# A change to a kernel

A Trainium2 kernel in raw Bass for eight cores. Each change is traced through the code before it is run; then its result is given, and at the end why.

## The inputs

From the reference program:

~~~python
D_MODEL = 1024
BATCH = 1
SEQ = 1024
DEPTH = 1
N_MEM = 256
MLSTM_HEADS = 4
MLSTM_HEAD_DIM = D_MODEL // 8
SB_HEADS = 4
SB_HEAD_DIM = D_MODEL // 16
MEM_HEADS = 4
MEM_HEAD_DIM = D_MODEL // 16
D_MLSTM = MLSTM_HEADS * MLSTM_HEAD_DIM
D_SB = SB_HEADS * SB_HEAD_DIM
D_MEMX = MEM_HEADS * MEM_HEAD_DIM
D_MIX = D_MLSTM + D_SB + D_MEMX
CONV_WIDTH = 4
CHUNK = 128
Q_BLOCK = 128
EPS = 1e-6
SPLIT_SIZES = (D_MLSTM,) * 5 + (MLSTM_HEADS, MLSTM_HEADS) + (D_SB,) * 4 + (D_MEMX,) * 2
D_IN = sum(SPLIT_SIZES)
kernel_name = "hybrid_mlstm_stickbreak_memxattn_layer"
_drawn_inputs = setup_inputs
def setup_inputs(seed: int = 0) -> dict:
    key = jax.random.key(seed)
    ks = jax.random.split(key, 16)
    f32 = jnp.float32
    nrm = lambda k, s: jax.random.normal(k, s, f32)
    return {
        "x": nrm(ks[0], (BATCH, SEQ, D_MODEL)),
        "mem": nrm(ks[1], (BATCH, N_MEM, D_MODEL)),
        "g_pre": 1.0 + 0.05 * nrm(ks[2], (D_MODEL,)),
        "w_in": nrm(ks[3], (D_MODEL, D_IN)) * D_MODEL ** -0.5,
        "conv_w": nrm(ks[4], (CONV_WIDTH, 2 * D_MLSTM)) * CONV_WIDTH ** -0.5,
        "conv_b": 0.01 * nrm(ks[5], (2 * D_MLSTM,)),
        "i_bias": 0.1 * nrm(ks[6], (MLSTM_HEADS,)),
        "f_bias": jnp.linspace(3.0, 6.0, MLSTM_HEADS, dtype=f32) + 0.1 * nrm(ks[7], (MLSTM_HEADS,)),
        "g_mlstm_head": 1.0 + 0.05 * nrm(ks[8], (D_MLSTM,)),
        "g_sb_head": 1.0 + 0.05 * nrm(ks[9], (D_SB,)),
        "g_mem_head": 1.0 + 0.05 * nrm(ks[10], (D_MEMX,)),
        "g_mem": 1.0 + 0.05 * nrm(ks[11], (D_MODEL,)),
        "w_mem_kv": nrm(ks[12], (D_MODEL, 2 * D_MEMX)) * D_MODEL ** -0.5,
        "w_out": nrm(ks[13], (D_MIX, D_MODEL)) * D_MIX ** -0.5,
        "g_post": 1.0 + 0.05 * nrm(ks[14], (D_MODEL,)),
    }
def setup_inputs(seed=0):
    import zlib
    import numpy as np
    out = dict(_drawn_inputs(seed))
    spreads = {}
    factors = {'conv_b': 21.575,
     'i_bias': 200.0,
     'g_mlstm_head': 15.199,
     'g_sb_head': 4.649,
     'g_mem_head': 4.639,
     'g_mem': 3.259}
    for name, (base, spread) in spreads.items():
        noise = np.random.default_rng([zlib.crc32(name.encode()), seed]).standard_normal(out[name].shape)
        drawn = base * np.exp(spread * noise) if base else spread * noise
        out[name] = __import__('jax').numpy.asarray(drawn.astype(out[name].dtype))
    for name, factor in factors.items():
        out[name] = (out[name] * factor).astype(out[name].dtype)
    return out
~~~

## The kernel

This version passes the check below. Parts that the changes do not touch are left out, as marked.

~~~python
from contextlib import ExitStack
import concourse.bass as bass
from concourse import mybir
ALU = mybir.AluOpType
ACT = mybir.ActivationFunctionType
AX_X = mybir.AxisListType.X
F32 = mybir.dt.float32
F32R = mybir.dt.float32r
BF16 = mybir.dt.bfloat16
NCORES = 8
P = 128
S = 1024
D = 1024
KT = D // P
NT = S // P
OWN = NT - 1
PRIOR = S - P
HALF = 512
NM = 256
H = 4
DH = 128
DA = 64
CW = 4
VW = DH + 1
# ... lines 25 to 31 left out
PW = 256
GW = 2 * H
VSW = PW + GW
HOME = {"k_s": "S0", "mem_k": "S1", "mem_v": "S2", "v_s": "T", "k_m0": "S1", "q_s": "S2", "q_c": "S0", "q_m0": "S2",
        "v_m0": "S0", "k_m1": "S1", "q_m1": "S2", "z_c": "K", "z_s": "T", "v_m1": "S0", "o_m0": "S2", "z_m0": "K",
        "o_m1": "T", "z_m1": "S1", "out2": "S2", "out3": "K", "out0": "H0", "out1": "H1"}
PANELS = list(HOME)
PANEL_COL = {"k_s": C_KS, "q_s": C_QS, "q_c": C_QC, "k_m0": C_KM, "k_m1": C_KM + PW, "q_m0": C_QM, "q_m1": C_QM + PW,
             "z_s": C_ZS, "z_c": C_ZC, "v_m0": C_VM, "v_m1": C_VM + PW, "o_m0": C_OM, "o_m1": C_OM + PW,
             "z_m0": C_ZM, "z_m1": C_ZM + PW}
IN_PANELS = list(PANEL_COL)
# ... lines 43 to 64 stand in the diff
LOW = 2 * KT
WEIGHTS_STAY = [(0, i, k) for k in range(KT) for i in range(2)] + [(1, 0, k) for k in range(KT)]
WEIGHTS_MOVE = [(i, 0, k) for k in range(KT) for i in range(2)] + [(0, 1, k) for k in range(KT)]
# ... lines 68 to 70 left out
def hybrid_block(nc, x, x_t, gate_in, mem, mem_t, params, w_in, w_vs, w_mem, w_out, g_post, out):
    with ExitStack() as ctx:
        def sem(name):
            return ctx.enter_context(nc.semaphore(name))
        at = {"next": -(-nc.sbuf_base // 64) * 64}
        size = {F32: 4, F32R: 4, BF16: 2}
        def region(nbytes):
            base = at["next"]
            at["next"] = base + -(-nbytes // 64) * 64
            assert at["next"] <= nc.sbuf_top, (at["next"], nc.sbuf_top)
# ... lines 81 to 113 left out
        def w_part(name, i):
            home = home_of(name)
            if home[0] == "H":
                n = int(home[1])
                return ht[:, i, :, PW * n:PW * n + PW]
            return (w_hi_of, w_lo_of)[i][home][:, :, :]
        def w_raw(name):
            home = home_of(name)
            if home[0] == "H":
                n = int(home[1])
                return x_raw[:, :, PW * n:PW * n + PW]
            return w_raw_of[home][:, :, :]
        mt = place(again(r_kst), "mt", [P, 2, KT, NM], F32R)
        m_raw = place(again(r_kst, KT * NM * 4), "m_raw", [P, KT, NM])
        k_stack = place(again(r_kst), "k_stack", [P, H, S], F32R)
# ... lines 129 to 133 left out
        k_s = place(again(r_k, 2 * S * 4), "k_s", [P, 2, S])
        ks_low = place(again(r_k, 2 * S * 4), "ks_low", [P, 2, S], F32R)
        q = again(r_k)
        yt_sc = [place(q, f"yt_sc_{part}", [P, H, P], F32R) for part in ("hi", "lo")]
# ... lines 138 to 141 left out
        v_s = place(again(r_v[1]), "v_s", [P, NT, H * DA])
# ... lines 143 to 146 left out
        rs_bc = place(again(r_bc), "rs_bc", [P, S])
# ... lines 148 to 154 left out
        k_c = place(r_c, "k_c", [P, 2, NM])
        v_c = place(r_c, "v_c", [P, 2, H * DA])
# ... lines 157 to 167 left out
        rm_bc = place(q, "rm_bc", [P, NM])
# ... lines 169 to 178 left out
        q_c = place(q, "q_c", [P, 2, P])
# ... lines 180 to 192 left out
        ident = place(r_c, "ident", [P, P])
# ... lines 194 to 203 left out
        rsx = place(r_c, "rsx", [P, NT + 2])
# ... lines 205 to 214 left out
        ps = ctx.enter_context(nc.psum_tensor("ps", [P, 8 * HALF], F32))
        def bank(b, n=HALF, off=0, parts=P):
            return ps[0:parts, b * HALF + off:b * HALF + off + n]
        s_par, s_gate, s_end, s_result, s_mt, s_mem = (sem(n) for n in (
            "s_par", "s_gate", "s_end", "s_result", "s_mt", "s_mem"))
        s_ks = [sem(f"s_ks{i}") for i in range(KT // 2)]
        s_xt = [sem(f"s_xt{i}") for i in range(KT)]
        s_x = [sem(f"s_x{i}") for i in range(3)]
        s_raw = {home: sem(f"s_raw_{home}") for home in ("S0", "S1", "S2", "T", "K", "H0", "H1", "H2")}
        ident_ready, consts_ready, warm_ready = sem("ident_ready"), sem("consts_ready"), sem("warm_ready")
        ks_hi, ks_lo, hi_done, lo_done, m_hi, m_lo = (sem(n) for n in (
            "ks_hi", "ks_lo", "hi_done", "lo_done", "m_hi", "m_lo"))
        sq_act, sq_dve, means_ready, factors_ready, bc_done, bc_ready = (sem(n) for n in (
            "sq_act", "sq_dve", "means_ready", "factors_ready", "bc_done", "bc_ready"))
        norms_ready = sem("norms_ready")
        kc_copied, ks_copied, kc_scaled, ks_scaled, ks_high, ks_lowed = (sem(n) for n in (
# ... lines 231 to 237 stand in the diff
            "fabs_ready", "fsoft", "lf_ready", "sums_done", "gm_ready", "gmt_done", "mrow_ready"))
        ct_done, cols_log, cols_ready, dm_masked, d_ready = (sem(n) for n in (
            "ct_done", "cols_log", "cols_ready", "dm_masked", "d_ready"))
        mem_scores_done, mx_ready, p_ready = sem("mem_scores_done"), sem("mx_ready"), sem("p_ready")
        p_turned, pct_ready, mem_sums_done = (sem(n) for n in ("p_turned", "pct_ready", "mem_sums_done"))
        z_done, k_ready, b_ready, a_ready, t_done, t_copied, av_done, os_ready = (sem(n) for n in (
            "z_done", "k_ready", "b_ready", "a_ready", "t_done", "t_copied", "av_done", "os_ready"))
        cv_scaled, cv_first, cv_sum, cv_sig, cv_out = (sem(n) for n in (
            "cv_scaled", "cv_first", "cv_sum", "cv_sig", "cv_out"))
        zsc_sig, y_sc = sem("zsc_sig"), sem("y_sc")
        ones_set = sem("ones_set")
        v_ready = [sem(f"v_ready{p}") for p in range(2)]
        kt_done, kw_ready, kv_done = sem("kt_done"), sem("kw_ready"), sem("kv_done")
        st_done, sd_ready, n_done, ns_first, cst_ready, inter_done, ns_done = (sem(n) for n in (
            "st_done", "sd_ready", "n_done", "ns_first", "cst_ready", "inter_done", "ns_done"))
        oz_sig, z_gated, g_done, y_m = (sem(n) for n in ("oz_sig", "z_gated", "g_done", "y_m"))
        yt_done, yt_high, yt_low = sem("yt_done"), sem("yt_high"), sem("yt_low")
        out_squared, res_ready = sem("out_squared"), sem("res_ready")
        self_act, self_dve, self_pool = sem("self_act"), sem("self_dve"), sem("self_pool")
        class Chain:
            def __init__(self, eng, s):
                self.eng, self.s, self.n = eng, s, 0
            def __call__(self, ins):
                ins.then_inc(self.s, 1)
# ... lines 262 to 271 left out
        def head_part(t, h):
            return t[DA * (h % 2):DA * (h % 2) + DA]
# ... lines 274 to 280 left out
        def _(sp):
# ... lines 282 to 284 left out
            def panel(name, after=()):
# ... lines 286 to 292 left out
                sp.dma_start(w_raw(name), src).then_inc(s_raw[HOME[name]], 16)
            for n in range(KT // 2):
                ks = slice(2 * n, 2 * n + 2)
                sp.dma_start(x_raw[:, ks, 0:HALF], x_t[0][:, ks, :]).then_inc(s_xt[n], 16)
            fetched.append("k_s")
            for n in range(KT // 2):
                ks = slice(2 * n, 2 * n + 2)
                sp.dma_start(x_raw[:, ks, HALF:S], x_t[1][:, ks, :]).then_inc(s_xt[KT // 2 + n], 16)
# ... lines 301 to 315 left out
            for h in range(H):
                sp.wait_ge(ks_lowed, h + 1)
                sp.dma_start(head_part(k_stack, h + 1)[:, h, :].bitcast(F32),
                             head_part(ks_low, h)[:, h // 2, :].bitcast(F32)).then_inc(ks_moved[h], 16)
# ... lines 320 to 348 left out
        def _(pool):
            chain = Chain(pool, self_pool)
            chain(pool.memset(ident[:, :], 0.0))
            pool.affine_select(out=ident[:, :], in_=ident[:, :], compare_op=ALU.not_equal, fill=1.0, base=0,
# ... lines 353 to 364 left out
            pool.affine_select(out=tri[:, 1, :], in_=tri[:, 1, :], compare_op=ALU.is_ge, fill=0.0, base=0,
                               pattern=[[1, P]], channel_multiplier=-1)
            pool.affine_select(out=maskb[:, :], in_=maskb[:, :], compare_op=ALU.is_gt, fill=NEG, base=0,
# ... lines 368 to 423 stand in the diff
                    pe.wait_ge(*release_of(before[-1]))
                return BANK[name]
            def product(dst, stat, move, passes, panel, first=0, end=3 * KT):
                for n in range(first, end):
                    i, j, k = passes[n]
                    if n == 0 and panel != "k_s":
                        wait_high(panel)
                    if n == LOW and panel != "k_s":
# ... lines 432 to 434 left out
            def features(name, panel, a, tok, first=0, end=3 * KT, src=htp):
                if first == 0:
                    open_group(name)
                last = product(bank(BANK[name], tok.stop - tok.start),
# ... lines 439 to 443 left out
            def tokens(name, panels, t, src=htp):
                open_group(name)
                for a, panel in enumerate(panels):
                    n = VSW if panel == "v_s" else PW
                    last = product(bank(BANK[name], n, PW * a), lambda i, k: src[i][:, k, P * t:P * t + P],
                                   lambda j, k: w_part(panel, j)[:, k, 0:n], WEIGHTS_MOVE, panel)
                last.then_inc(pj_done, 1)
# ... lines 451 to 461 left out
            for half in range(2):
                tok = slice(HALF * half, HALF * half + HALF)
                for n in range(KT // 2):
# ... lines 465 to 470 left out
                    if n:
                        if half == 0:
                            pe.wait_ge(ks_lo, n)
                        for a in range(2):
                            features(f"k_s{half}{a}", "k_s", a, tok, LOW + 2 * n - 2, LOW + 2 * n)
                if half == 0:
                    pe.wait_ge(ks_lo, KT // 2)
                for a in range(2):
                    features(f"k_s{half}{a}", "k_s", a, tok, LOW + KT - 2)
            pe.wait_ge(m_lo, KT)
            for n in range(2):
                features(f"mem_k{n}", "mem_k", n, slice(0, NM), src=mtp)
            for t in range(2):
                tokens(f"mem_v{t}", ("mem_v",), t, mtp)
            for t in range(NT):
                tokens(f"v_s{t}", ("v_s",), t)
# ... lines 487 to 494 stand in the diff
                pe.wait_ge(consts_ready, 1)
                pe.matmul(bank(7, OWN * H, H), tri[:, 0, :], lf[:, 0:OWN, :], start=True, stop=False,
                          skip_group_check=True)
                pe.matmul(bank(7, OWN * H), ones[:, :], lf_behind[:, :, :], start=False, stop=False,
                          skip_group_check=True)
                pe.matmul(bank(7, H, NT * H), tri[:, 1, :], lf[:, OWN, :], start=False, stop=True,
                          skip_group_check=True).then_inc(sums_done, 1)
            def key_part(a, half, part):
                features(f"k_m{a}{half}", f"k_m{a // 2}", a % 2, slice(HALF * half, HALF * half + HALF), KT * part,
                         KT * part + KT)
            def queries_turned():
                pe.wait_ge(qt_ready, 1)
                pe.wait_ge(bc_ready, 2)
                for m in range(2):
                    pe.transpose(bank(4, P, P * m), sq[:, P * m:P * m + P], ident[:, :])
                for h in range(H):
                    last = pe.transpose(bank(5, P, P * h), q_twice[:, h, :, :].rearrange("p a e -> p (a e)"),
                                        ident[:, :])
                last.then_inc(qt_done, 1)
            def maxima_turned():
                pe.wait_ge(gm_ready, 1)
                pe.transpose(bank(7, P, 0, H), gm[:, :], ident[:, :])
                pe.transpose(bank(7, P, P, H), la[:, OWN, :], ident[:, :]).then_inc(gmt_done, 1)
# ... lines 518 to 524 left out
            def sb_scores(h):
                if h == 0:
                    pe.wait_ge(p_ready, 1)
                else:
                    pe.wait_ge(k_ready, h)
                    pe.wait_ge(b_ready, h)
                pe.wait_ge(ks_high, h + 1)
                pe.wait_ge(ks_moved[h], 16)
                k = k_stack[:, h, :]
                for n in range(2):
                    keys = slice(HALF * n, HALF * n + HALF)
                    pe.matmul(bank(4 + n), q_hi[:, h, :], k[:, keys], start=True, stop=False)
                    pe.matmul(bank(4 + n), head_part(qs_lo, h)[:, h, :], head_part(k, h)[:, keys], start=False,
                              stop=(n == 0))
                pe.matmul(bank(5, P, HALF - P), identb[:, :], maskb[:, :], start=False, stop=True).then_inc(z_done, 1)
# ... lines 540 to 569 left out
            def mem_scores():
                pe.wait_ge(q_ready, 2)
                pe.wait_ge(q_low, 1)
                pe.wait_ge(kc_scaled, 1)
                for h in range(H):
                    last = pe.matmul(bank(4 + h % 2, NM, NM * (h // 2)), head_part(q_c, h)[:, h // 2, :],
                                     head_part(k_c, h)[:, h // 2, :], start=True, stop=True)
                last.then_inc(mem_scores_done, 1)
            def mem_turn(part):
                if part == 0:
                    pe.wait_ge(p_ready, 1)
                    pe.wait_ge(cols_log, 1)
                else:
                    pe.wait_ge(pct_ready, 1)
                for i in range(H):
                    c = P * (H * part + i)
                    last = pe.transpose(bank(6, P, P * i), pc[:, c:c + P], ident[:, :])
                last.then_inc(p_turned, 1)
# ... lines 588 to 651 left out
            def turn_sc():
                pe.wait_ge(y_sc, 1)
                for m in range(H):
                    last = pe.transpose(bank(6, P, P * m), gates[:, HALF + P * m:HALF + P * m + P], ident[:, :])
                last.then_inc(yt_done, 1)
            def turn_m(p):
# ... lines 658 to 662 left out
                    pe.wait_ge(sd_ready, 2)
                for n in range(2):
# ... lines 665 to 684 stand in the diff
            key_part(1, 0, 1)
            mem_values()
# ... lines 687 to 691 left out
            sb_scores(2)
# ... lines 693 to 698 left out
            sb_scores(3)
# ... lines 700 to 738 left out
            tokens("z_sc", ("z_s", "z_c"), OWN)
            inter(0)
            for half in range(2):
                for part in range(3):
# ... lines 743 to 750 stand in the diff
            values(1, 3)
            turn_keys(1, 1)
# ... lines 753 to 764 left out
            open_group("oz1")
# ... lines 766 to 771 left out
            tokens_of(1, "z_m1", 0, 3 * KT).then_inc(pj_done, 1)
            def y_part(k, i):
                return yt_sc[i][:, k - H, :] if k >= H else yt_m[k // 2][i][:, k % 2, :]
            def output_b(ks, first, last_of_all):
                for k in ks:
                    for n, (i, j) in enumerate(PASSES):
                        for a, panel in enumerate(("out2", "out3")):
                            ins = pe.matmul(bank(BANK["out_b"], PW, PW * a), y_part(k, i), w_part(panel, j)[:, k, :],
# ... lines 780 to 783 left out
            def output_a(ks, first, last_of_all):
                for k in ks:
                    for n, (i, j) in enumerate(PASSES):
                        ins = pe.matmul(bank(BANK["out_a"]), y_part(k, i), htp[j][:, k, 0:HALF],
# ... lines 788 to 794 left out
            wait_low("out1")
            output_a(early, True, False)
            open_group("out_b")
            wait_low("out3")
# ... lines 799 to 806 left out
        def _(act):
            chain = Chain(act, self_act)
            def func(dst, src, f, **kwargs):
                return act.activation(dst, src, f, **kwargs)
            act.dma_start(w_raw("k_s")[:, 0:2, :], w_in[IN_PANELS.index("k_s")][:, 0:2, :]).then_inc(s_ks[0], 16)
            act.dma_start(pt[:, :], params).then_inc(s_par, 16)
            for n in range(1, KT // 2):
                ks = slice(2 * n, 2 * n + 2)
                act.dma_start(w_raw("k_s")[:, ks, :], w_in[IN_PANELS.index("k_s")][:, ks, :]).then_inc(s_ks[n], 16)
# ... lines 816 to 822 stand in the diff
                func(w_part(name, 0), w_raw(name), ACT.Copy).then_inc(w_hi, 1)
            def x_high(half, n):
                tok = slice(HALF * half, HALF * half + HALF)
                act.wait_ge(s_xt[KT // 2 * half + n], 16)
                for k in (2 * n, 2 * n + 1):
                    func(ht[:, 0, k, tok], x_raw[:, k, tok], ACT.Copy, scale=pt[:, PT_GPRE + k:PT_GPRE + k + 1]
                         ).then_inc(hi_done, 1)
            def copy_group(name, dst, n, copied, count):
                act.wait_ge(pj_done, G[name] + 1)
                func(dst, bank(BANK[name], n), ACT.Copy).then_inc(copied, 1)
                act.wait_ge(copied, count)
                act.sem_inc(bank_free[BANK[name]], 1)
            def squares(src, t):
                chain(func(ps[:, 4 * HALF:6 * HALF], src, ACT.Square, accum_out=ssx[:, t:t + 1]))
                act.sem_inc(sq_act, 1)
            act.wait_ge(s_par, 16)
            for n in range(KT // 2):
                act.wait_ge(s_ks[n], 16)
                ks = slice(2 * n, 2 * n + 2)
                func(w_part("k_s", 0)[:, ks, :], w_raw("k_s")[:, ks, :], ACT.Copy).then_inc(ks_hi, 1)
# ... lines 843 to 863 left out
            squares(mraw[:, 0, :], NT)
            for n in range(2):
                copy_group(f"mem_v{n}", v_c[:, n, :], NM, kc_copied, n + 3)
# ... lines 867 to 870 left out
            chain(func(rsx[:, :], rsx[:, :], ACT.Ln))
            func(rsx[:, :], rsx[:, :], ACT.Exp, scale=-0.5).then_inc(factors_ready, 1)
            high("k_m0")
            high("q_s")
            high("q_c")
# ... lines 876 to 887 stand in the diff
            for i in range(2):
                func(q_twice[:, :, i, :], bank(b, PW).rearrange("p (h e) -> p h e", h=H), ACT.Copy, scale=own_rs)
            func(sq[:, 0:PW], bank(b, PW, PW), ACT.Copy, scale=own_rs).then_inc(qt_ready, 1)
# ... lines 891 to 893 left out
            func(q_hi[:, :, :].rearrange("p m t -> p (m t)"), bank(5), ACT.Copy).then_inc(q_ready, 1)
            func(q_c[:, :, :].rearrange("p m t -> p (m t)"), bank(4, PW), ACT.Copy).then_inc(q_ready, 1)
            high("q_m0")
            act.wait_ge(mx_ready, 1)
            for h in range(H):
                at_max = 2 * (h % 2) + h // 2
                c = func(pc[:, NM * h:NM * h + NM], bank(4 + h % 2, NM, NM * (h // 2)), ACT.Exp,
                         bias=nmx[:, at_max:at_max + 1], scale=DA ** -0.5, accum_out=sums[:, h:h + 1])
            c.then_inc(p_ready, 1)
            act.wait_ge(cols_log, 1)
            func(cols[:, 0:NT + 1, :], cols[:, 0:NT + 1, :], ACT.Exp).then_inc(cols_ready, 1)
# ... lines 905 to 909 left out
            def conv_first(kind, a):
                src, first, dst, c = conv_tile(kind, a)
                act.wait_ge(cv_scaled, conv_no(kind, a))
                func(dst, src[:, first:], ACT.Identity, bias=pt[:, PT_CB + c:PT_CB + c + 1],
                     scale=pt[:, PT_CW + 3 * KT + c:PT_CW + 3 * KT + c + 1]).then_inc(cv_first, 1)
            def conv_sigmoid(kind, a):
                src, first, dst, c = conv_tile(kind, a)
                act.wait_ge(cv_sum, conv_no(kind, a))
                func(src[:, first:], dst, ACT.Sigmoid).then_inc(cv_sig, 1)
            z = ps[:, 4 * HALF:6 * HALF]
            def sb_keep(h):
# ... lines 921 to 923 left out
                func(keep_of(h)[:, :], z, ACT.Sigmoid, scale=-(DA ** -0.5)).then_inc(k_ready, 1)
            def sb_beta(h):
                if h:
                    act.wait_ge(t_done, 2 * h)
                func(beta[:, :], z, ACT.Sigmoid, scale=DA ** -0.5).then_inc(b_ready, 1)
            def copy_values(p, n, t):
                name = f"v_m{p}_{t}"
                act.wait_ge(pj_done, G[name] + 1)
                func(v_m[p][:, t, :, 0:DH], bank(BANK[name], PW).rearrange("p (h e) -> p h e", h=2), ACT.Copy,
                     scale=rsx[:, t:t + 1]).then_inc(v_ready[p], 1)
                act.wait_ge(v_ready[p], n + 1)
                act.sem_inc(bank_free[BANK[name]], 1)
            def turned_shares(part):
                act.wait_ge(p_turned, part + 1)
                func(pc_t[:, HALF * part:HALF * part + HALF], bank(6), ACT.Copy).then_inc(pct_ready, 1)
# ... lines 939 to 973 left out
            conv_sigmoid("k", 1)
            high("q_m1")
            for n, t in enumerate(V_ORDER[4:6]):
                copy_values(0, n + 4, t)
            high("z_c")
            high("z_s")
            for n, t in enumerate(V_ORDER[6:]):
                copy_values(0, n + 6, t)
            high("v_m1")
            conv_first("q", 2)
            conv_first("q", 3)
            conv_sigmoid("q", 2)
            conv_sigmoid("q", 3)
            high("o_m0")
            conv_first("k", 2)
# ... lines 989 to 1021 stand in the diff
            act.wait_ge(pj_done, G["out_b"] + 1)
            func(bank(4), bank(BANK["out_b"]), ACT.Square, accum_out=sso[:, 0:1]).then_inc(out_squared, 1)
            act.wait_ge(pj_done, G["out_a"] + 1)
            func(bank(5), bank(BANK["out_a"]), ACT.Square, accum_out=sso[:, 1:2]).then_inc(out_squared, 1)
# ... lines 1026 to 1030 left out
        def _(dve):
            chain = Chain(dve, self_dve)
            def squares(src, t):
                chain(dve.scalar_tensor_tensor(out=ps[:, 6 * HALF:8 * HALF], in0=src, scalar=1.0, in1=src, op0=ALU.mult,
                                               op1=ALU.mult, accum_out=ssx[:, t:t + 1]))
                dve.sem_inc(sq_dve, 1)
            def x_low(half, n):
                tok = slice(HALF * half, HALF * half + HALF)
                for k in (2 * n, 2 * n + 1):
                    dve.wait_ge(hi_done, KT * half + k + 1)
                    dve.scalar_tensor_tensor(out=ht[:, 1, k, tok], in0=x_raw[:, k, tok],
                                             scalar=pt[:, PT_GPRE + k:PT_GPRE + k + 1],
                                             in1=ht[:, 0, k, tok].bitcast(F32), op0=ALU.mult, op1=ALU.subtract
# ... lines 1044 to 1054 stand in the diff
                dve.wait_ge(ks_hi, n + 1)
                ks = slice(2 * n, 2 * n + 2)
                dve.tensor_tensor(w_part("k_s", 1)[:, ks, :], w_raw("k_s")[:, ks, :],
                                  w_part("k_s", 0)[:, ks, :].bitcast(F32), ALU.subtract).then_inc(ks_lo, 1)
            for n in range(KT // 2):
                x_low(1, n)
            low("mem_k")
            for k in range(KT):
                dve.wait_ge(m_hi, k + 1)
                dve.scalar_tensor_tensor(out=mt[:, 1, k, :], in0=m_raw[:, k, :],
                                         scalar=pt[:, PT_GMEM + k:PT_GMEM + k + 1], in1=mt[:, 0, k, :].bitcast(F32),
                                         op0=ALU.mult, op1=ALU.subtract).then_inc(m_lo, 1)
            low("mem_v")
# ... lines 1068 to 1073 stand in the diff
            squares(xr_67[:, 1, :], 7)
            dve.wait_ge(s_mem, 16)
            squares(mraw[:, 1, :], NT + 1)
# ... lines 1077 to 1080 left out
            dve.tensor_scalar(rsx[:, :], ssx[:, :], 1.0 / D, EPS, ALU.mult, ALU.add).then_inc(means_ready, 1)
            dve.wait_ge(factors_ready, 1)
            def low_part_of_keys(h):
# ... lines 1084 to 1097 stand in the diff
            chain(dve.tensor_tensor(gt[:, :, :], gt[:, :, :], gbias.unsqueeze(1).broadcast_to([P, NT, 2 * H]), ALU.add))
# ... lines 1099 to 1104 stand in the diff
            dve.wait_ge(fsoft, 1)
            chain(dve.scalar_tensor_tensor(out=lf[:, :, :], in0=f_pre, scalar=0.0, in1=fabs[:, :, :], op0=ALU.min,
                                           op1=ALU.subtract))
            chain(dve.tensor_tensor(lf[:, :, :], lf[:, :, :], per_head(ok), ALU.mult))
            dve.wait_ge(consts_ready, 1)
            for h in range(H):
# ... lines 1111 to 1118 stand in the diff
            chain(dve.tensor_reduce(gm[:, :], prior.rearrange("p t h -> p h t"), AX_X, ALU.max))
# ... lines 1120 to 1127 stand in the diff
            dve.wait_ge(gmt_done, 1)
            chain(dve.tensor_reduce(mp[:, :], bank(7, P, 0, H), AX_X, ALU.max))
            chain(dve.tensor_tensor_scan(mrow[:, 0, :], ones[0:H, :], bank(7, P, P, H), NEG, ALU.mult, ALU.max))
            chain(dve.tensor_scalar(mrow[:, 0, :], mrow[:, 0, :], mp[:, :], None, ALU.max))
            dve.tensor_scalar(mdiag[:, :], ident[0:H, 0:H], mp[:, :], None, ALU.mult)
            dve.tensor_scalar(mrow[:, 1, :], mrow[:, 0, :], -1.0, None, ALU.mult).then_inc(mrow_ready, 1)
            dve.wait_ge(mem_scores_done, 1)
            chain(dve.tensor_reduce(mx[:, :], ps[:, 4 * HALF:6 * HALF].rearrange("p (h m) -> p h m", h=H), AX_X,
                                    ALU.max))
            dve.tensor_scalar(nmx[:, :], mx[:, :], -(DA ** -0.5), None, ALU.mult).then_inc(mx_ready, 1)
            dve.wait_ge(ct_done, 1)
            chain(dve.tensor_copy(mm[:, :, :].rearrange("p a h -> p (a h)"), bank(6, 2 * H)))
            dve.tensor_tensor(cols[:, 0:OWN, :], prior, mm[:, 0, :].unsqueeze(1).broadcast_to([P, OWN, H]),
                              ALU.subtract)
            dve.tensor_tensor(cols[:, OWN, :], mm[:, 0, :], mm[:, 1, :], ALU.subtract)
            dve.scalar_tensor_tensor(out=cols[:, NT, :], in0=bcol[:, :], scalar=-1.0, in1=mm[:, 1, :], op0=ALU.mult,
                                     op1=ALU.subtract)
            dve.tensor_copy(cols[:, NT + 1, :], la[:, OWN, :]).then_inc(cols_log, 1)
            dve.tensor_tensor(dm[:, :, :], bank(7).rearrange("p (h t) -> p h t", h=H),
                              maskd[:, :].unsqueeze(1).broadcast_to([P, H, P]), ALU.add).then_inc(dm_masked, 1)
            def conv_scale(kind, a):
                src = conv_tile(kind, a)[0]
                if kind == "q":
# ... lines 1151 to 1155 left out
                    dve.tensor_tensor(src, src, rs_bc[:, PRIOR - HALO:S], ALU.mult).then_inc(cv_scaled, 1)
                else:
                    b = BANK[f"k_m{a}0"]
                    dve.wait_ge(pj_done, G[f"k_m{a}1"] + 1)
                    dve.tensor_tensor(src, ps[:, b * HALF:b * HALF + S], rs_bc[:, :], ALU.mult).then_inc(cv_scaled, 1)
# ... lines 1161 to 1163 left out
            def conv_taps(kind, a):
# ... lines 1165 to 1167 left out
                for j in (2, 1, 0):
# ... lines 1169 to 1171 left out
                    ins = dve.scalar_tensor_tensor(out=o, in0=src[:, max(first - back, 0):width - back], scalar=w,
# ... lines 1173 to 1175 left out
                ins.then_inc(cv_sum, 1)
# ... lines 1177 to 1181 left out
            def sb_scan(h):
                keep = keep_of(h)
                dve.wait_ge(k_ready, h + 1)
                chain(dve.tensor_tensor_scan(keep[:, S - 1::-1], keep[:, S - 1::-1], keep[:, S - 1::-1], 1.0, ALU.mult,
                                             ALU.bypass))
            def sb_share(h):
                dve.wait_ge(b_ready, h + 1)
                dve.tensor_tensor(beta[:, 0:S - 1], beta[:, 0:S - 1], keep_of(h)[:, 1:S], ALU.mult
                                  ).then_inc(a_ready, 1)
            def sb_turned(h, part):
                dve.wait_ge(t_done, 2 * h + part + 1)
# ... lines 1193 to 1207 stand in the diff
            sb_turned(1, 1)
            sb_share(2)
            conv_scale("q", 1)
            conv_taps("k", 0)
            sb_turned(2, 0)
            sb_scan(3)
            sb_turned(2, 1)
            conv_scale("k", 1)
            sb_share(3)
            conv_taps("q", 0)
# ... lines 1218 to 1223 stand in the diff
            dve.tensor_copy(os_[:, :, :].rearrange("p h e -> p (h e)"), bank(7)).then_inc(os_ready, 1)
            dve.memset(v_m[0][:, :, :, DH:VW], 1.0).then_inc(ones_set, 1)
            conv_gate("q", 0)
# ... lines 1227 to 1234 left out
            chain(dve.tensor_scalar(ss8[:, :], ss8[:, :], 1.0 / DA, EPS, ALU.mult, ALU.add))
            dve.wait_ge(cv_out, conv_no("k", 1))
            def weighted_keys(p, r):
                n = len(ROUNDS) * p + r
                dve.wait_ge(kt_done, n + 1)
                if n >= 2:
                    dve.wait_ge(kv_done, n - 1)
                tiles = ROUNDS[r]
                w = cols[:, tiles[0]:tiles[-1] + 1, 2 * p:2 * p + 2]
                m = len(tiles)
                dve.tensor_tensor(kw[:, r % 2, 0:2 * m, :].rearrange("p (t h) e -> p t h e", h=2),
                                  bank(4, 2 * m * P).rearrange("p (t h e) -> p t h e", h=2, e=P),
                                  w.unsqueeze(3).broadcast_to([P, m, 2, P]), ALU.mult).then_inc(kw_ready, 1)
# ... lines 1248 to 1262 left out
            def pair_sums(p):
                hs = slice(2 * p, 2 * p + 2)
                dve.wait_ge(inter_done, p + 1)
                for n in range(2):
                    h = 2 * p + n
                    ins = dve.scalar_tensor_tensor(out=ns[:, h, :], in0=bank(7, VW, VW * n),
                                                   scalar=cols[:, OWN, h:h + 1], in1=ns[:, h, :], op0=ALU.mult,
                                                   op1=ALU.add)
                ins.then_inc(ns_done, 1)
# ... lines 1272 to 1296 left out
            def pair_out(p):
                for n in range(2):
                    h = 2 * p + n
                    ins = dve.scalar_tensor_tensor(out=gates[:, P * h:P * h + P], in0=ns[:, h, 0:DH],
                                                   scalar=cf4[:, h:h + 1], in1=sq[:, P * h:P * h + P], op0=ALU.mult,
                                                   op1=ALU.mult)
                ins.then_inc(y_m, 1)
            def turned_low(n, dst, width, first):
                dve.wait_ge(yt_high, n)
                for m in range(width // P):
                    ins = dve.scalar_tensor_tensor(out=dst[1][:, m, :], in0=bank(6, P, P * m),
# ... lines 1308 to 1313 stand in the diff
            conv_scale("q", 2)
            conv_scale("q", 3)
            weighted_keys(0, 2)
# ... lines 1317 to 1322 stand in the diff
            conv_gate("q", 3)
# ... lines 1324 to 1329 stand in the diff
                                           in1=gates[:, HALF:D], op0=ALU.mult, op1=ALU.mult))
            dve.sem_inc(bank_free[BANK["z_sc"]], 1)
            pair_sums(0)
            conv_gate("k", 2)
            dve.wait_ge(norms_ready, 1)
            chain(dve.tensor_tensor(cf8[:, :], ss8[:, :], r8[:, :], ALU.mult))
            chain(dve.tensor_tensor(os_[:, :, :], os_[:, :, :], cf8[:, :].unsqueeze(2).broadcast_to([P, 2 * H, DA]),
                                    ALU.mult))
# ... lines 1338 to 1357 stand in the diff
            gate_pair(1)
            pair_factors(1)
            pair_out(1)
            turned_low(3, yt_m[1], PW, 2)
# ... lines 1362 to 1364 left out
            for n, (name, first) in enumerate((("out_b", HALF), ("out_a", 0))):
                dve.wait_ge(out_squared, n + 1)
                chain(dve.tensor_tensor(result[:, first:first + HALF], bank(BANK[name]), gpost[:, first:first + HALF],
                                        ALU.mult))
            dve.wait_ge(norms_ready, 3)
            for half in range(2):
                cs = slice(HALF * half, HALF * half + HALF)
                dve.scalar_tensor_tensor(out=result[:, cs], in0=result[:, cs], scalar=rso[:, :], in1=x_own[:, cs],
                                         op0=ALU.mult, op1=ALU.add).then_inc(res_ready, 1)
def kernel(**inputs):
# ... lines 1375 to 1412 left out
    args = [nc.dram_tensor(n, maps[0][n].shape, f32, kind="ExternalInput").ap() for n in names]
    args.append(nc.dram_tensor("out", (P, D), f32, kind="ExternalOutput").ap())
# ... lines 1415 to 1417 left out
~~~

## The check

Each version is built for the chip and then run in the instruction-level simulator with its race detector on. The run must end, and the outputs must be finite and agree with the reference within bounds. A version can fail by a data race, a semaphore race, a deadlock, NaN or inf, wrong values, a read of memory that it has not written, or a refusal by the build. The simulator fills memory that was never written with NaN and refuses most reads of bytes that still belong to an earlier tile.

## Change 1, to the kernel above

~~~diff
--- before.py
+++ after.py
@@ -43,22 +43,17 @@
 LAST_USE = {"k_s": "k_s11", "mem_k": "mem_k1", "mem_v": "mem_v1", "v_s": "v_s7", "k_m0": "k_m11", "q_s": "q_sc", "q_c": "q_sc",
             "q_m0": "q_m1", "v_m0": "v_m0_6", "k_m1": "k_m31", "q_m1": "q_m3", "z_s": "z_sc", "z_c": "z_sc",
             "o_m0": "oz0", "z_m0": "oz0"}
-HI_ORDER = ["mem_k", "mem_v", "v_s", "k_m0", "q_s", "q_c", "q_m0", "v_m0", "k_m1", "q_m1", "z_c", "z_s", "v_m1",
-            "o_m0", "z_m0", "o_m1", "z_m1", "out2", "out3", "out0", "out1"]
-LOW_POOL = ["v_s", "k_m0", "q_c", "q_m0", "v_m0", "k_m1", "q_m1", "z_c", "z_s", "v_m1", "o_m0", "z_m0", "o_m1",
-            "z_m1", "out2", "out0", "out1"]
-LOW_DVE = ["mem_k", "mem_v", "q_s", "out3"]
-PIECE = 2
+SPLIT = ["mem_k", "mem_v", "v_s", "k_m0", "q_s", "q_c", "q_m0", "v_m0", "k_m1", "q_m1", "z_c", "z_s", "v_m1",
+         "o_m0", "z_m0", "o_m1", "z_m1", "out2", "out3", "out0", "out1"]
 BANK = {"k_s00": 0, "k_s01": 1, "k_s10": 2, "k_s11": 3, "mem_k0": 0, "mem_k1": 1, "mem_v0": 2, "mem_v1": 3}
 BANK |= {f"v_s{t}": t % 4 for t in range(NT)}
 BANK |= {"q_sc": 0, "k_m00": 2, "k_m01": 3, "k_m10": 0, "q_m0": 2, "q_m1": 3, "k_m11": 1}
 V_ORDER = [OWN] + list(range(OWN))
 BANK |= {f"v_m0_{t}": (n + 2) % 4 for n, t in enumerate(V_ORDER)}
 BANK |= {"q_m2": 0, "q_m3": 1, "k_m20": 2, "k_m21": 3, "z_sc": 0, "k_m30": 2, "k_m31": 3}
-BANK |= {f"v_m1_{t}": (1, 0)[n] for n, t in enumerate(V_ORDER[:2])}
-BANK |= {"oz0": 1}
-BANK |= {f"v_m1_{t}": (2, 3, 0)[n % 3] for n, t in enumerate(V_ORDER[2:])}
-BANK |= {"oz1": 1, "out_b": 3, "out_a": 2}
+BANK |= {f"v_m1_{OWN}": 1, "oz0": 0}
+BANK |= {f"v_m1_{t}": (1, 2, 3)[t % 3] for t in range(OWN)}
+BANK |= {"oz1": 0, "out_b": 3, "out_a": 2}
 GROUPS = list(BANK)
 G = {name: n for n, name in enumerate(GROUPS)}
 WARM_UP = 10
@@ -231,7 +226,7 @@
             "kc_copied", "ks_copied", "kc_scaled", "ks_scaled", "ks_high", "ks_lowed"))
         ks_moved = [sem(f"ks_moved{h}") for h in range(H)]
         qt_ready, qt_done, q_ready, q_low = sem("qt_ready"), sem("qt_done"), sem("q_ready"), sem("q_low")
-        w_hi, w_lo, w_lo_dve = sem("w_hi"), sem("w_lo"), sem("w_lo_dve")
+        w_hi, w_lo = sem("w_hi"), sem("w_lo")
         pj_done = sem("pj_done")
         bank_free = [sem(f"bank_free{b}") for b in range(4)]
         fabs_ready, fsoft, lf_ready, sums_done, gm_ready, gmt_done, mrow_ready = (sem(n) for n in (
@@ -368,56 +363,13 @@
                                pattern=[[-1, P]], channel_multiplier=1)
             pool.affine_select(out=maskd[:, :], in_=maskd[:, :], compare_op=ALU.is_ge, fill=NEG, base=0,
                                pattern=[[1, P]], channel_multiplier=-1).then_inc(consts_ready, 1)
-            lowered = []
-            def low(name):
-                assert name == LOW_POOL[len(lowered)], name
-                lowered.append(name)
-                pool.wait_ge(w_hi, HI_ORDER.index(name) + 1)
-                raw, hi, lo = w_raw(name), w_part(name, 0), w_part(name, 1)
-                for k in range(0, KT, PIECE):
-                    ks = slice(k, k + PIECE)
-                    ins = pool.tensor_tensor(lo[:, ks, :], raw[:, ks, :], hi[:, ks, :].bitcast(F32), ALU.subtract)
-                ins.then_inc(w_lo, 1)
-            low("v_s")
-            low("k_m0")
-            low("q_c")
-            pool.wait_ge(bc_ready, 1)
-            pool.wait_ge(ks_copied, 4)
-            for m in range(2):
-                for n in range(2):
-                    ks = slice(HALF * n, HALF * n + HALF)
-                    ins = pool.tensor_tensor(k_s[:, m, ks], k_s[:, m, ks], rs_bc[:, ks], ALU.mult)
-                ins.then_inc(ks_scaled, 1)
-            pool.wait_ge(bc_ready, 2)
-            pool.wait_ge(factors_ready, 1)
-            pool.wait_ge(kc_copied, 4)
-            pool.tensor_tensor(k_c[:, :, :], k_c[:, :, :], rm_bc[:, :].unsqueeze(1).broadcast_to([P, 2, NM]), ALU.mult)
-            pool.tensor_tensor(v_c[:, :, :], v_c[:, :, :], rsx[:, NT:NT + 2].unsqueeze(2).broadcast_to([P, 2, H * DA]),
-                               ALU.mult).then_inc(kc_scaled, 1)
-            low("q_m0")
-            low("v_m0")
-            low("k_m1")
-            low("q_m1")
-            low("z_c")
-            low("z_s")
-            low("v_m1")
-            low("o_m0")
-            low("z_m0")
-            low("o_m1")
-            low("z_m1")
-            low("out2")
-            low("out0")
-            low("out1")
         @block.tensor
         def _(pe):
             htp, mtp = (ht[:, 0], ht[:, 1]), (mt[:, 0], mt[:, 1])
             def wait_high(name):
-                pe.wait_ge(w_hi, HI_ORDER.index(name) + 1)
+                pe.wait_ge(w_hi, SPLIT.index(name) + 1)
             def wait_low(name):
-                if name in LOW_DVE:
-                    pe.wait_ge(w_lo_dve, LOW_DVE.index(name) + 1)
-                else:
-                    pe.wait_ge(w_lo, LOW_POOL.index(name) + 1)
+                pe.wait_ge(w_lo, SPLIT.index(name) + 1)
             def open_group(name):
                 before = [n for n in GROUPS[:G[name]] if BANK[n] == BANK[name]]
                 if before:
@@ -487,8 +439,8 @@
                 if t == 5:
                     pe.wait_ge(factors_ready, 1)
                     for m in range(NT + 2):
-                        last = pe.matmul(bank(4 + m // 4, P, P * (m % 4)), rsx[:, m:m + 1].broadcast_to([P, P]),
-                                         ident[:, :], start=True, stop=True)
+                        last = pe.transpose(bank(4 + m // 4, P, P * (m % 4)), rsx[:, m:m + 1].broadcast_to([P, P]),
+                                            ident[:, :])
                     last.then_inc(bc_done, 1)
             def gate_sums():
                 pe.wait_ge(lf_ready, 1)
@@ -665,20 +617,20 @@
                     c = P * (2 * p + n)
                     last = pe.transpose(bank(6, P, P * n), gates[:, c:c + P], ident[:, :])
                 last.then_inc(yt_done, 1)
+            tokens("q_sc", ("q_s", "q_c"), OWN)
             key_part(0, 0, 0)
-            tokens("q_sc", ("q_s", "q_c"), OWN)
             gate_sums()
+            queries_turned()
             key_part(0, 0, 1)
-            queries_turned()
             maxima_turned()
+            mem_scores()
             key_part(0, 0, 2)
-            mem_scores()
             maxima_spread()
             key_part(0, 1, 0)
+            sb_scores(0)
+            mem_turn(0)
             key_part(0, 1, 1)
             key_part(0, 1, 2)
-            sb_scores(0)
-            mem_turn(0)
             key_part(1, 0, 0)
             sb_scores(1)
             mem_turn(1)
@@ -743,8 +695,8 @@
                     key_part(3, half, part)
             values(1, OWN)
             turn_sc()
+            tokens("oz0", ("o_m0", "z_m0"), OWN)
             values(1, 0)
-            tokens("oz0", ("o_m0", "z_m0"), OWN)
             values(1, 1)
             values(1, 2)
             turn_keys(1, 0)
@@ -816,7 +768,7 @@
             act.preload_act_table_set("natural_log_exp_and_others")
             raised = []
             def high(name):
-                assert name == HI_ORDER[len(raised)], name
+                assert name == SPLIT[len(raised)], name
                 raised.append(name)
                 act.wait_ge(s_raw[HOME[name]], 16 * sum(HOME[n] == HOME[name] and n != "k_s"
                                                         for n in PANELS[:PANELS.index(name) + 1]))
@@ -876,12 +828,12 @@
             act.wait_ge(bc_done, 1)
             func(rs_bc[:, :], ps[:, 4 * HALF:6 * HALF], ACT.Copy).then_inc(bc_ready, 1)
             func(rm_bc[:, :], bank(6, NM), ACT.Copy).then_inc(bc_ready, 1)
+            for h in range(H):
+                act.wait_ge(ks_scaled, h // 2 + 1)
+                func(head_part(k_stack, h)[:, h, :], head_part(k_s, h)[:, h // 2, :], ACT.Copy).then_inc(ks_high, 1)
             act.wait_ge(fabs_ready, 1)
             chain(func(fabs[:, :, :], fabs[:, :, :], ACT.Exp, scale=-1.0))
             func(fabs[:, :, :], fabs[:, :, :], ACT.Ln, bias=onec[:, :]).then_inc(fsoft, 1)
-            for h in range(H):
-                act.wait_ge(ks_scaled, h // 2 + 1)
-                func(head_part(k_stack, h)[:, h, :], head_part(k_s, h)[:, h // 2, :], ACT.Copy).then_inc(ks_high, 1)
             own_rs = rsx[:, OWN:OWN + 1]
             act.wait_ge(pj_done, G["q_sc"] + 1)
             b = BANK["q_sc"]
@@ -989,33 +941,33 @@
             act.wait_ge(pj_done, G["z_sc"] + 1)
             func(gates[:, HALF:D], bank(BANK["z_sc"]), ACT.Sigmoid, scale=own_rs).then_inc(zsc_sig, 1)
             conv_sigmoid("k", 2)
+            high("z_m0")
             norm_factors(1, slice(0, 2 * H + 2))
             act.preload_act_table_set("sigmoid_and_others")
-            high("z_m0")
+            conv_first("k", 3)
             high("o_m1")
-            conv_first("k", 3)
             copy_values(1, 0, V_ORDER[0])
             turned_high(1, yt_sc, HALF, H)
-            copy_values(1, 1, V_ORDER[1])
-            conv_sigmoid("k", 3)
-            for n, t in enumerate(V_ORDER[2:4]):
-                copy_values(1, n + 2, t)
-            high("z_m1")
             def gate_sigmoid(p):
                 act.wait_ge(pj_done, G[f"oz{p}"] + 1)
                 if p:
                     act.wait_ge(z_gated, 1)
                 func(og[:, :], bank(BANK[f"oz{p}"]), ACT.Sigmoid, scale=own_rs).then_inc(oz_sig, 1)
+            conv_sigmoid("k", 3)
             gate_sigmoid(0)
+            high("z_m1")
+            copy_values(1, 1, V_ORDER[1])
+            high("out2")
+            copy_values(1, 2, V_ORDER[2])
+            copy_values(1, 3, V_ORDER[3])
+            high("out3")
             copy_values(1, 4, V_ORDER[4])
-            high("out2")
+            high("out0")
             copy_values(1, 5, V_ORDER[5])
-            high("out3")
             turned_high(2, yt_m[0], PW, 0)
+            high("out1")
             copy_values(1, 6, V_ORDER[6])
-            high("out0")
             copy_values(1, 7, V_ORDER[7])
-            high("out1")
             gate_sigmoid(1)
             norm_factors(2, slice(2 * H + 2, 3 * H))
             turned_high(3, yt_m[1], PW, 2)
@@ -1044,11 +996,11 @@
                                              ).then_inc(lo_done, 1)
             lowered = []
             def low(name):
-                assert name == LOW_DVE[len(lowered)], name
+                assert name == SPLIT[len(lowered)], name
                 lowered.append(name)
-                dve.wait_ge(w_hi, HI_ORDER.index(name) + 1)
+                dve.wait_ge(w_hi, SPLIT.index(name) + 1)
                 dve.tensor_tensor(w_part(name, 1), w_raw(name), w_part(name, 0).bitcast(F32), ALU.subtract
-                                  ).then_inc(w_lo_dve, 1)
+                                  ).then_inc(w_lo, 1)
             dve.wait_ge(s_par, 16)
             for n in range(KT // 2):
                 x_low(0, n)
@@ -1068,6 +1020,7 @@
             dve.wait_ge(ident_ready, 1)
             dve.tensor_copy(sel[:, :, :], ident[0:H, 0:H].unsqueeze(2).broadcast_to([H, H, P]))
             dve.wait_ge(warm_ready, 1)
+            low("v_s")
             dve.wait_ge(s_x[0], 16)
             squares(xr_45[:, 1, :], 5)
             dve.wait_ge(s_x[1], 16)
@@ -1084,14 +1037,26 @@
                 dve.wait_ge(ks_high, h + 1)
                 dve.tensor_tensor(head_part(ks_low, h)[:, h // 2, :], head_part(k_s, h)[:, h // 2, :],
                                   head_part(k_stack, h)[:, h, :].bitcast(F32), ALU.subtract).then_inc(ks_lowed, 1)
-            for t in range(NT):
+            def values_scaled(t):
                 dve.wait_ge(pj_done, G[f"v_s{t}"] + 1)
                 b = BANK[f"v_s{t}"]
                 dve.tensor_scalar(gt[:, t, :], bank(b, GW, PW), rsx[:, t:t + 1], None, ALU.mult)
                 chain(dve.tensor_scalar(v_s[:, t, :], bank(b, PW), rsx[:, t:t + 1], None, ALU.mult))
                 dve.sem_inc(bank_free[b], 1)
-                if t == 4:
-                    low("q_s")
+            for t in range(4):
+                values_scaled(t)
+            low("k_m0")
+            values_scaled(4)
+            low("q_s")
+            values_scaled(5)
+            low("q_c")
+            dve.wait_ge(bc_ready, 1)
+            dve.wait_ge(ks_copied, 4)
+            for m in range(2):
+                dve.tensor_tensor(k_s[:, m, :], k_s[:, m, :], rs_bc[:, :], ALU.mult).then_inc(ks_scaled, 1)
+            values_scaled(6)
+            low_part_of_keys(0)
+            values_scaled(7)
             def per_head(t):
                 return t.unsqueeze(2).broadcast_to([P, NT, H])
             dve.wait_ge(s_gate, 16)
@@ -1099,6 +1064,7 @@
             i_pre, f_pre = gt[:, :, 0:H], gt[:, :, H:2 * H]
             dve.scalar_tensor_tensor(out=fabs[:, :, :], in0=f_pre, scalar=-1.0, in1=f_pre, op0=ALU.mult, op1=ALU.max
                                      ).then_inc(fabs_ready, 1)
+            low_part_of_keys(1)
             chain(dve.tensor_scalar(okneg[:, :], ok, -1.0, -NEG, ALU.add, ALU.mult))
             chain(dve.tensor_tensor(la[:, :, :], i_pre, per_head(ok), ALU.mult))
             chain(dve.tensor_tensor(la[:, :, :], la[:, :, :], per_head(okneg[:, :]), ALU.add))
@@ -1111,8 +1077,13 @@
                 ins = dve.tensor_tensor_scan(lf_behind[:, ::-1, h], ones[:, 0:OWN], lf[:, OWN - 1::-1, h], 0.0,
                                              ALU.mult, ALU.add)
             ins.then_inc(lf_ready, 1)
-            low_part_of_keys(0)
-            low_part_of_keys(1)
+            low_part_of_keys(2)
+            low_part_of_keys(3)
+            dve.wait_ge(bc_ready, 2)
+            dve.wait_ge(kc_copied, 4)
+            dve.tensor_tensor(k_c[:, :, :], k_c[:, :, :], rm_bc[:, :].unsqueeze(1).broadcast_to([P, 2, NM]), ALU.mult)
+            dve.tensor_tensor(v_c[:, :, :], v_c[:, :, :], rsx[:, NT:NT + 2].unsqueeze(2).broadcast_to([P, 2, H * DA]),
+                              ALU.mult).then_inc(kc_scaled, 1)
             dve.wait_ge(sums_done, 1)
             prior = la[:, 0:OWN, :]
             chain(dve.tensor_tensor(prior, prior, bank(7, OWN * H, H).rearrange("p (t h) -> p t h", h=H), ALU.add))
@@ -1120,8 +1091,6 @@
             dve.tensor_tensor(gm[:, :], gm[:, :], bank(7, H), ALU.max)
             dve.tensor_copy(bcol[:, :], bank(7, H, NT * H))
             dve.tensor_tensor(la[:, OWN, :], la[:, OWN, :], bank(7, H, NT * H), ALU.subtract).then_inc(gm_ready, 1)
-            low_part_of_keys(2)
-            low_part_of_keys(3)
             dve.wait_ge(q_ready, 1)
             dve.tensor_tensor(qs_lo[:, :, :].rearrange("p m t -> p (m t)"), bank(5),
                               q_hi[:, :, :].rearrange("p m t -> p (m t)").bitcast(F32), ALU.subtract).then_inc(q_low, 1)
@@ -1193,15 +1162,17 @@
                 if part == 0:
                     dve.wait_ge(a_ready, h + 1)
                 dve.tensor_copy(share_of(h)[:, HALF * part:HALF * part + HALF], bank(6)).then_inc(t_copied, 1)
+            low("q_m0")
+            sb_scan(0)
+            sb_share(0)
             for h in range(H):
                 dve.wait_ge(ks_moved[h], 16)
             conv_scale("k", 0)
-            sb_scan(0)
-            sb_share(0)
             sb_scan(1)
             sb_turned(0, 0)
             sb_turned(0, 1)
             sb_share(1)
+            low("v_m0")
             sb_turned(1, 0)
             sb_scan(2)
             conv_scale("q", 0)
@@ -1218,6 +1189,7 @@
             conv_taps("q", 1)
             conv_gate("k", 0)
             sb_turned(3, 0)
+            low("k_m1")
             sb_turned(3, 1)
             conv_taps("k", 1)
             dve.wait_ge(av_done, H)
@@ -1308,6 +1280,9 @@
                                                    scalar=pt[:, PT_GHEAD + first + m:PT_GHEAD + first + m + 1],
                                                    in1=dst[0][:, m, :].bitcast(F32), op0=ALU.mult, op1=ALU.subtract)
                 ins.then_inc(yt_low, 1)
+            low("q_m1")
+            low("z_c")
+            low("z_s")
             dve.wait_ge(cols_ready, 1)
             weighted_keys(0, 0)
             weighted_keys(0, 1)
@@ -1317,6 +1292,7 @@
             decayed_scores(0)
             weighted_keys(0, 3)
             conv_taps("q", 2)
+            low("v_m1")
             first_values(0)
             conv_taps("q", 3)
             conv_gate("q", 2)
@@ -1324,6 +1300,7 @@
             state_copy(0)
             conv_scale("k", 2)
             conv_taps("k", 2)
+            low("o_m0")
             own_rs = rsx[:, OWN:OWN + 1]
             dve.wait_ge(zsc_sig, 1)
             chain(dve.scalar_tensor_tensor(out=gates[:, HALF:D], in0=bank(BANK["z_sc"]), scalar=own_rs,
@@ -1338,20 +1315,26 @@
             dve.tensor_tensor(gates[:, HALF:D], gates[:, HALF:D], os_[:, :, :].rearrange("p h e -> p (h e)"), ALU.mult
                               ).then_inc(y_sc, 1)
             conv_scale("k", 3)
+            low("z_m0")
             conv_taps("k", 3)
             dve.memset(v_m[1][:, :, :, DH:VW], 1.0).then_inc(ones_set, 1)
+            turned_low(1, yt_sc, HALF, H)
             conv_gate("k", 3)
-            turned_low(1, yt_sc, HALF, H)
-            weighted_keys(1, 0)
+            low("o_m1")
             gate_pair(0)
             pair_factors(0)
             pair_out(0)
+            low("z_m1")
+            weighted_keys(1, 0)
+            low("out2")
             weighted_keys(1, 1)
+            low("out3")
             weighted_keys(1, 2)
             turned_low(2, yt_m[0], PW, 0)
             weighted_keys(1, 3)
+            low("out0")
             decayed_scores(1)
-            low("out3")
+            low("out1")
             first_values(1)
             state_copy(1)
             pair_sums(1)
~~~

### Trace

Step 1. Hunks in order.
- Constants: one list `SPLIT` replaces `HI_ORDER`, `LOW_POOL` and `LOW_DVE`. Banks of `v_m1_*`, `oz0` and `oz1` change.
- `w_lo_dve` goes.
- Pool loses all its `low` calls and the scaling of `k_s`, `k_c` and `v_c`.
- `wait_high` and `wait_low` index `SPLIT`.
- The broadcast of `rsx` becomes `pe.transpose`, banks 4 to 6.
- PE: `q_sc`, `queries_turned`, `mem_scores`, `sb_scores(0)` and `mem_turn(0)` move earlier. `oz0` precedes `values(1, 0)`.
- ACT: the key copies precede the `fabs` work, and the tail of highs and copies is reordered.
- DVE: takes every `low`, the scalings (`ks_scaled`, `kc_scaled`) and `values_scaled`. Its tail is reordered.

Step 2. Do the asserts in `low` and `high` hold? DVE calls mem_k, mem_v, v_s, k_m0, q_s, q_c, q_m0, v_m0, k_m1, q_m1, z_c, z_s, v_m1, o_m0, z_m0, o_m1, z_m1, out2, out3, out0, out1. That is `SPLIT`, 21 names. The printed ACT tail gives o_m0, z_m0, o_m1, z_m1, out2, out3, out0, out1, in the same order. `w_lo` now has one producer and value index + 1, so `wait_low("v_s")` is 3. No second engine increments it.

Step 3. Is the transpose the same value? The matmul gives sum over k of rsx[k]·ident[k,n] = rsx[n] in every row. The transpose of the broadcast gives out[m,n] = in[n,m] = rsx[n]. It is fp32 into a fp32 PSUM tensor, each output 128 columns inside one bank, and nothing accumulates, so a transpose that clears bits does no harm. `factors_ready` covers `rsx`, and 10 columns are all read after ACT's `Exp`.

Step 4. The v_s loop. `v_s4` needs bank 0 released by `values_scaled(0)`, and `v_s5` needs bank 1. DVE runs t = 0..3 first, then `low("k_m0")`, t = 4, `low("q_s")`, t = 5, `low("q_c")`. ACT issues `high("q_c")` before `act.wait_ge(bc_done, 1)`, so DVE's wait for the high part does not depend on the broadcast. PE finishes `v_s5`, then emits the broadcast; DVE waits `bc_ready` 1 only after `values_scaled(5)`. `v_s6` needs bank 2, released by t = 2, and `v_s7` bank 3. No circle.

Step 5. Key scaling. DVE waits `bc_ready` 1 and `ks_copied` 4, then increments `ks_scaled` to 1 and 2. ACT waits `h // 2 + 1`, that is 1, 1, 2, 2, before the copies to `k_stack`. `low_part_of_keys(h)` overwrites the `k_s` bytes in place, since both are placed at the same offset. Could head 0's overwrite hit head 1's source? Head 0 is partitions 0 to 63 and head 1 is 64 to 127 of the same m, so they are disjoint, and each waits `ks_high` h + 1. DVE's read of its own scaled `k_s` is covered through `ks_scaled` to ACT to `ks_high`. Both SBUF inputs of each subtract start in the same quadrant (0 or 64), so the hang that the Trainium skill describes in "VectorE: DVE Perf Modes" is not reached.

Step 6. Does ACT's new order block DVE? `low_part_of_keys(1)` wants `ks_high` 2 and comes after `fabs_ready`. ACT finishes all four copies before waiting `fabs_ready`, and they need only `ks_scaled` 2. `fsoft` follows. The circle does not form.

Step 7. `k_c` and `v_c` on DVE: `rm_bc` comes from ACT under `bc_ready` 2, the sources under `kc_copied` 4, `rsx` under the earlier `factors_ready`. `kc_scaled` rides on the second, in-order instruction. The shapes [P,2,NM] and [P,2,256] match their broadcasts.

Step 8. The PE middle. `gate_sums` needs `lf_ready`, which DVE gives without any result of `queries_turned`. DVE's `kc_scaled` work precedes its `sums_done` wait and needs nothing newer. `queries_turned` waits `bc_ready` 2, so banks 4 and 5 are drained. DVE then sends `gm_ready`, waits `q_ready` 1 (after `qt_done`, PE already past it), sends `q_low`, and waits `gmt_done`. `mem_scores` waits `q_ready` 2 and `q_low` 1, so both readers of banks 4 and 5 are done. `maxima_turned` writes bank 7 only after `gm_ready`, which trails DVE's reads of bank 7.

Step 9. `sb_scores(0)` now precedes `key_part(0, 1, 1)`. Banks 4 and 5 are released by `p_ready`, which follows `mx_ready`, so both readers are past. `mem_turn(0)` waits `cols_log`, after DVE's `mm` copy from bank 6. DVE's `sb_scan(0)` now precedes the `ks_moved` waits: it rewrites in place a buffer ACT had already written, so it adds no footprint. `conv_scale("k", 0)` still stands behind those waits and needs `k_m01`, which PE completes before `sb_scores(1)`.

Step 10. Can the new `low` calls hold DVE for ever? `low("q_m0")`: ACT raises it before `mx_ready`, closed. `low("v_m0")` stands before `conv_taps("k", 0)`; it would stick if ACT ran `conv_sigmoid("k", 0)` before `high("v_m0")`. Those ACT lines (939 to 973) are left out. `low("k_m1")` comes after `conv_scale("k", 1)`, hence after `k_m11`, the last use of S1's `k_m0`. `low("q_m1")` needs `conv_sigmoid("k", 1)`, fed by `conv_taps("k", 1)` earlier on DVE. `low("z_c")` and `low("z_s")` need copies of v_m0 tiles 3 and 4, ahead of `weighted_keys(0, 0)`; whether PE takes those tiles before a product waiting on `kw_ready` is in left-out lines. These remain the open places.

Step 11. New banks. v_m1_7 is 1, oz0 is 0, v_m1_0..6 are 1, 2, 3, 1, 2, 3, 1, oz1 is 0, out_b 3, out_a 2. PE order `values(1, OWN)`, oz0, `values(1, 0)` equals the `GROUPS` order, so `pj_done` indices agree. oz0 follows z_sc in bank 0, freed by `dve.sem_inc(bank_free[BANK["z_sc"]], 1)`. v_m1_0 waits for v_m1_7's copy, v_m1_3 for v_m1_0's, v_m1_6 for v_m1_3's. Each copy waits `v_ready[p]` n + 1 before it frees, and n runs 0..7 in order.

Step 12. The tail. DVE reaches `conv_scale("k", 3)` after `norms_ready` 1; ACT gives that after `high("z_m0")`, whose DMA needs z_sc done, already past. ACT's `conv_first("k", 3)` waits for that scale. `turned_low(1)` needs `turned_high(1)`, which needs v_m1_7 and `y_sc`, both available. ACT then does `conv_sigmoid("k", 3)` (taps already done), and `gate_sigmoid(0)` needs oz0, whose low part `z_m0` DVE made before the taps. `gate_pair(0)` follows, then `low("z_m1")`. `weighted_keys(1, 0)` needs `turn_keys(1, 0)`, which follows v_m1_2 and `conv_gate("k", 3)`.

Step 13. out2 and out3 reuse homes freed by oz0. out0 covers token columns 0 to 255 and out1 256 to 511, last used by v_m1_1 and v_m1_3. ACT now raises out0 after copying v_m1_3. With the new banks v_m1_4, v_m1_5 and v_m1_6 wait only for the copies of v_m1_1, v_m1_2 and v_m1_3, all before that raise. The exact waits of these DMAs are left out.

Step 14. Weighing. No fault appears in the printed lines. The riskiest new access is DVE's in-place scaling and lowering of `k_s`, closed by `act.wait_ge(ks_scaled, h // 2 + 1)` and `dve.wait_ge(ks_high, h + 1)`. The residual risk is a deadlock at `low("v_m0")` or `low("z_c")`. The forecast is a pass.

Verdict before the run: it passes the check (chance of passing: 84 in 100).

### Result

The version failed with a data race.

~~~text
RaceCondition: Single-core race (core 0)
READ(onec_136) without proper synchronization with prior op WRITE(onec_136) which is Pool instruction #11, but this READ is only synchronized with Pool instructions through #7.
Prior Instruction I-238 :  PL Memset out=[dt.float32@onec_136_set:[[1, 128], [1, 1]]] mode=Const constant=1065353216 
Current Instruction I-2192 : ACT Activation wait:S[self_act]>=7 out=[dt.float32@fabs_120_set:[[32, 128], [1, 32]]] in=[dt.float32@fabs_120_set:[[32, 128], [1, 32]], dt.float32@onec_136_set:[[1, 128], [1, 1]], 1, 0] func=ActivationFunctionType.Ln  update:S[fsoft]++1
Prior Instruction Traceback:
  File 
~~~

## Trying a fix

ACT's `Ln` reads `onec` as its bias, while its knowledge of Pool stops at #7; the memset of `onec` is Pool #11. Its own wait, `self_act` >= 7, only covers the preceding `Exp`. Before the change, Pool's `low("v_s")` stood after all constants, so `w_lo` reached PE's v_s products, then DVE through `pj_done` and ACT through `fabs_ready`. Moving `low("v_s")` to DVE cut that path. DVE waits for `consts_ready` only after `fsoft`, too late for `Ln`. ACT needs an order after #11. Pool's last remaining instruction increments `consts_ready`, so waiting for it on ACT covers the memset, which likely stands in the left-out constant lines. Printed PE and DVE readers of the masks and the scan's `ones` already follow such a wait; `sel` follows `ident_ready`.

~~~diff
--- before.py
+++ after.py
@@ -832,4 +832,5 @@
                 act.wait_ge(ks_scaled, h // 2 + 1)
                 func(head_part(k_stack, h)[:, h, :], head_part(k_s, h)[:, h // 2, :], ACT.Copy).then_inc(ks_high, 1)
+            act.wait_ge(consts_ready, 1)
             act.wait_ge(fabs_ready, 1)
             chain(func(fabs[:, :, :], fabs[:, :, :], ACT.Exp, scale=-1.0))
~~~

The new wait orders the bias read after Pool #11. It should close no circle: Pool's constant work formerly preceded `low("v_s")`, on which the v_s products and `fabs_ready` depended. `consts_ready` keeps its single increment, and no space is added. The main risk is a second fault hidden by the first, such as another lost Pool order or a deadlock at `low("v_m0")` or `low("z_c")`, whose surrounding lines are left out. A pass is more likely. Chance of passing: 77 in 100.

The patched version passed the check.

The run confirms that ACT's wait closes the race and that no second fault or deadlock stood behind it; the patched version was not run on a chip. It cures the fault and keeps the whole change. The wait orders slightly more than needed: it stands before the `Exp`, which does not read `onec`, and covers Pool's later mask selects too. The place of the memset was inferred from left-out lines. By the printed lines the wait could also stand between the `Exp` and the `Ln`; that was not run.

## Why change 1 failed

The rule comes from the message and from the Trainium skill's overview: engines run independently and only semaphores order them. The same Ln was protected in the passing kernel only indirectly, by a signal that Pool raised after building its constants. The added wait is a real order, so it cures the race.

The order is missing on a chip too. The memset is very early and the Ln late, so a stale bias is possible but likely rare; not run.

The trace in hindsight. Step 2 stopped short: its counts are right, but it missed an order. It closed the move of `low` with "No second engine increments it", which counts the values of `w_lo` but never asks what else Pool's increment had proved. Each wait on it had also certified Pool's earlier memsets and selects.

Step 6 followed `fabs_ready` and `fsoft` only for a circle. It passed over the operand `bias=onec[:, :]` without asking which signal orders its writer. The memset itself is in left-out lines, but an ACT constant with no printed wait for it was visible.

Step 14 therefore named the wrong riskiest access, and its forecast of a pass was false. Its feared deadlocks at `low("v_m0")` and `low("z_c")` did not occur: the patched version keeps those calls and passes.

To carry over. When an engine's work and its semaphore increments move to another engine, list the buffers the old engine wrote earlier, constants and bias operands included, and find for each reader a wait that still covers that write.
